# A change to a kernel

A Trainium2 kernel in Tile. Each change is traced through the code before it is run; then its result is given, and at the end why.

## The inputs

From the reference program:

~~~python
D_MODEL = 1024
BATCH = 1
SEQ = 1024
DEPTH = 1
SSM_EXPAND = 2
SSM_D_INNER = SSM_EXPAND * D_MODEL
SSM_HEAD_DIM = 64
SSM_HEADS = SSM_D_INNER // SSM_HEAD_DIM
SSM_GROUPS = 4
SSM_HEADS_PER_GROUP = SSM_HEADS // SSM_GROUPS
SSM_D_STATE = 128
SSM_CONV = 4
SSM_CHUNK = 128
SSM_BC_DIM = SSM_GROUPS * SSM_D_STATE
SSM_CONV_DIM = SSM_D_INNER + 2 * SSM_BC_DIM
SSM_NORM_GROUP = SSM_D_INNER // SSM_GROUPS
SSM_DT_MIN = 0.001
SSM_DT_MAX = 0.1
LRU_WIDTH = 1280
LRU_BLOCKS = 10
LRU_BLOCK = LRU_WIDTH // LRU_BLOCKS
LRU_CONV = 4
LRU_C = 8.0
FFN_HIDDEN = -(-8 * D_MODEL // (3 * 256)) * 256
RMS_EPS = 1e-6
N_GATES = 2 * D_MODEL
IN_PROJ_DIM = N_GATES + SSM_D_INNER + SSM_CONV_DIM + SSM_HEADS + 2 * LRU_WIDTH
IN_SPLITS = (
    N_GATES,
    N_GATES + SSM_D_INNER,
    N_GATES + SSM_D_INNER + SSM_CONV_DIM,
    N_GATES + SSM_D_INNER + SSM_CONV_DIM + SSM_HEADS,
    N_GATES + SSM_D_INNER + SSM_CONV_DIM + SSM_HEADS + LRU_WIDTH,
)
~~~

The reference program's inputs, by name, type and shape:

~~~text
x: float32 [1, 1024, 1024]
norm1_w: float32 [1, 1024]
w_in: float32 [1, 1024, 9760]
b_branch_gate: float32 [1, 2048]
ssm_conv_w: float32 [1, 4, 3072]
ssm_conv_b: float32 [1, 3072]
ssm_dt_bias: float32 [1, 32]
ssm_a_log: float32 [1, 32]
ssm_d: float32 [1, 32]
ssm_norm_w: float32 [1, 2048]
w_out_ssm: float32 [1, 2048, 1024]
lru_conv_w: float32 [1, 4, 1280]
lru_conv_b: float32 [1, 1280]
lru_w_r: float32 [1, 10, 128, 128]
lru_b_r: float32 [1, 1280]
lru_w_i: float32 [1, 10, 128, 128]
lru_b_i: float32 [1, 1280]
lru_lambda: float32 [1, 1280]
w_out_lru: float32 [1, 1280, 1024]
w_out: float32 [1, 1024, 1024]
norm2_w: float32 [1, 1024]
w_ffn_in: float32 [1, 1024, 5632]
w_ffn_out: float32 [1, 2816, 1024]
norm_f_w: float32 [1024]
~~~

## The kernel

This version passes the check below. Parts that the changes do not touch are left out, as marked.

~~~python
from contextlib import ExitStack
import concourse.bass as bass
import concourse.tile as tile
from concourse import mybir
from concourse.masks import make_identity
from concourse._compat import with_exitstack
F32 = mybir.dt.float32
F32R = mybir.dt.float32r
AF = mybir.ActivationFunctionType
ALU = mybir.AluOpType
PSUM = bass.MemoryType.PSUM
DRAM = bass.MemoryType.DRAM
P = 128
D = 1024
T = 1024
H = T // 2
KD = D // P
NH = 32
NG = 4
HPG = NH // NG
HD = 64
NCH = T // P
DIN = 2048
NLRU = 10
LRUW = NLRU * P
FF = 2816
NFF = FF // P
EPS = 1e-6
C_GATE = 0
C_Z = 2048
C_X = 4096
C_B = 6144
C_C = 6656
C_DT = 7168
C_LX = 7200
C_LG = 8480
PJ_GATE = 0
PJ_Z = 16
PJ_X = 32
PJ_B = 48
PJ_C = 52
PJ_LX = 56
PJ_LG = 66
PARAM_SIZES = dict(
    n1=8, gb=16, cw=24 * 4, cb=24, dsk=16, snw=16, lcw=10 * 4, lcb=10, lbr=10, lbi=10, lam=10, n2=8, nf=8,
)
PARAM_OFF = {}
# ... lines 48 to 51 left out
NPARAM = _o
WARM = 12
NUNIT = 22
NPART = 2
NLAST = NFF - 8 * NPART
@with_exitstack
def hybrid_block(ctx, tc, xT, w_in, w_dt, w_os, w_ol, w_o, w_fi, w_fo, w_fl, lru_w, params, heads, out):
    nc = tc.nc
    V, S, G, PE = nc.vector, nc.scalar, nc.gpsimd, nc.tensor
    const = ctx.enter_context(tc.tile_pool(name="const", bufs=1))
    wpool = ctx.enter_context(tc.tile_pool(name="wpool", bufs=2, reuse_waits="tile"))
    dram = ctx.enter_context(tc.tile_pool(name="dram", bufs=1, space=DRAM))
    def load(dst, src):
        nc.sync.dma_start(out=dst, in_=src)
    def store(dst, src):
        nc.sync.dma_start(out=dst, in_=src)
    pinned = {}
    def pin(ins):
        e = ins.ins.engine
        if e in pinned:
            tc.add_manual_dep(
                ins.ins,
                pinned[e],
                mybir.DependencyInfo(mybir.DependencyClass.NoSync, mybir.DependencyReason.DATA),
                reason="order",
            )
        pinned[e] = ins.ins.name
    def split(hi, lo, src):
        ins = S.copy(hi, src)
        V.tensor_tensor(lo, src, hi.bitcast(F32), op=ALU.subtract)
        return ins
    def split_scaled(hi, lo, src, col):
        S.activation(hi, src, AF.Copy, scale=col)
        V.scalar_tensor_tensor(lo, src, col, hi.bitcast(F32), op0=ALU.mult, op1=ALU.subtract)
    raw_gates = 4
    last_gates = 2
    early = 6
    late = 2
    order = [PJ_GATE + i for i in range(raw_gates)]
    def x_tiles(g, b):
        return [PJ_X + g * 4 + b * 2 + j for j in range(2)]
    def z_tiles(g, b):
        return [PJ_Z + g * 4 + b * 2 + j for j in range(2)]
# ... lines 95 to 97 left out
    for g in range(NG):
        n = 2 if g < 2 else 1
        fills[g, 0] = x_tiles(g, 1) + z_tiles(g, 0) + [PJ_GATE + gate_next + i for i in range(n)]
        gate_next += n
        if g < NG - 1:
            fills[g, 1] = [PJ_B + g + 1, PJ_C + g + 1] + x_tiles(g + 1, 0) + z_tiles(g, 1)
        else:
            fills[g, 1] = z_tiles(g, 1) + [PJ_GATE + i for i in range(gate_next, 16 - last_gates)]
        order += fills[g, 0] + fills[g, 1]
    for j in range(NLRU):
        order += [PJ_LX + j, PJ_LG + j]
    order += [PJ_GATE + i for i in range(16 - last_gates, 16)]
    wseq = [(w_in[f], KD) for f in order]
    wseq_in = len(wseq)
    wo_order = [list(range(KD)), [4, 0, 5, 1, 6, 2, 7, 3]]
    wseq += [(w_o[d], KD) for h in range(2) for d in wo_order[h]]
    wseq_out = len(wseq)
    wready = []
    wnext = [0]
    wstop = [wseq_in]
    def prefetch_w(parts=1):
        i = len(wready)
        if i == wstop[0]:
            return
        src, kt = wseq[i]
        raw = wpool.tile([P, kt, P], F32, name="raw", tag="raw", bufs=2)
        hi = wpool.tile([P, kt, P], F32R, name="whi", tag="whi")
        lo = wpool.tile([P, kt, P], F32R, name="wlo", tag="wlo")
        n = kt // parts
        for k in range(0, kt, n):
            load(raw[:, k : k + n], src[:, k : k + n])
            split(hi[:, k : k + n], lo[:, k : k + n], raw[:, k : k + n])
        wready.append((hi, lo))
    def next_w(n=1):
        i = wnext[0]
        wnext[0] = i + 1
        while len(wready) < min(i + 1 + n, wstop[0]):
            prefetch_w()
        w = wready[i]
        wready[i] = None
        return w
    def mm3(ps, wts, xs, ks=None):
        n = len(xs)
        for i in ks if ks is not None else range(n):
            wh, wl = wts(i)
            xh, xl = xs[i]
            PE.matmul(ps, wh, xh, start=i == 0, stop=False)
            PE.matmul(ps, wl, xh, start=False, stop=False)
            PE.matmul(ps, wh, xl, start=False, stop=i == n - 1)
    def rms_scale(dst, sq, ps, scale, eps):
        ps = ps[:, : sq.shape[-1]]
        PE.matmul(ps, ones, sq, start=True, stop=True)
        S.activation(dst, ps, AF.Sqrt, bias=eps, scale=scale)
        V.reciprocal(dst, dst)
    def rms_scale_soon(dst, parts, ps, scale, eps):
# ... lines 153 to 162 left out
        r = const.tile([P, 4], F32, name="rms", tag="rms", bufs=4)[:, :nb]
# ... lines 164 to 170 left out
    hcol = [slice(0, H), slice(H, T)]
    def unit(pool, dt_=F32R, name="un"):
        return pool.tile([P, 2, H], dt_, name=name, tag="un")
    def act_pair(pool, src):
        u = unit(pool)
        hi, lo = u[:, 0, :], u[:, 1, :]
        split(hi, lo, src)
        return hi, lo
    def temp(name="tm", dt_=F32):
        return tp.tile([P, H], dt_, name=name, tag="tm")
    def load_half(src, name="ld"):
        t_ = temp(name)
        load(t_, src)
        return t_
    par = const.tile([P, NPARAM], F32, name="par")
    load(par, params)
    prefetch_w(2)
    def pcol(name, i=0):
        o = PARAM_OFF[name] + i
        return par[:, o : o + 1]
    def psl(name):
        return par[:, PARAM_OFF[name] : PARAM_OFF[name] + PARAM_SIZES[name]]
    ident = const.tile([P, P], F32, name="ident")
    make_identity(nc, ident)
    ones = const.tile([P, P], F32, name="ones")
    V.memset(ones, 1.0)
    epst = const.tile([P, 2], F32, name="epst")
    V.memset(epst[:, 0:1], EPS)
    V.memset(epst[:, 1:2], 4.0 * EPS)
    tri = const.tile([P, P], F32, name="tri")
    G.memset(tri, 1.0)
    G.affine_select(out=tri, in_=tri, pattern=[[1, P]], compare_op=ALU.is_ge, fill=0.0, base=0, channel_multiplier=-1)
    ustr = const.tile([P, P], F32, name="ustr")
    G.memset(ustr, 1.0)
    G.affine_select(out=ustr, in_=ustr, pattern=[[-1, P]], compare_op=ALU.is_gt, fill=0.0, base=0, channel_multiplier=1)
    with tc.tile_pool(name="warm", bufs=1, space=PSUM) as wp_:
        wps = wp_.tile([P, P], F32, name="wps")
        for _ in range(WARM):
            PE.matmul(wps, ones, ones, start=True, stop=True)
    half = const.tile([P, 16 + 96 + 24 + 20], F32, name="half")
# ... lines 211 to 217 left out
    hb = const.tile([P, 2, NH], F32, name="hb")
    anat = const.tile([P, NH], F32, name="anat")
    lsp = const.tile([P, NLRU], F32, name="lsp")
    cc = const.tile([P, NLRU], F32, name="cc")
    ncc = const.tile([P, NLRU], F32, name="ncc")
    cs_d = dram.tile([2, P, P], F32, name="cs_d")
    ecs_d = dram.tile([2, P, P], F32, name="ecs_d")
    gate_d = [dram.tile([P, T], F32, name=f"gate_d{i}") for i in range(16)]
    yn_d = [dram.tile([P, T], F32, name=f"yn_d{i}") for i in range(16)]
    yl_d = [dram.tile([P, T], F32, name=f"yl_d{i}") for i in range(NLRU)]
    res_d = [dram.tile([P, T], F32, name=f"res_d{i}") for i in range(KD)]
    ty_d = [dram.tile([P, T], F32, name=f"ty_d{i}") for i in range(16)]
    tl_d = [dram.tile([P, T], F32, name=f"tl_d{i}") for i in range(8)]
    t_d = [dram.tile([P, T], F32, name=f"t_d{i}") for i in range(8 * NPART)]
    act_d = [dram.tile([P, T], F32, name=f"act_d{i}") for i in range(NFF)]
    def row(t_):
        return t_.rearrange("p a b -> p (a b)")
    def t_store(pool, src, dst, k, swap=False):
        u1, u2 = unit(pool, F32, "tu"), unit(pool, F32, "tu")
        for u, i in ((u1, k), (u2, k + 4)):
# ... lines 238 to 251 left out
    with ExitStack() as st1:
        cst = st1.enter_context(tc.tile_pool(name="cst", bufs=1, reuse_waits="tile", side="right"))
        dt = cst.tile([P, NCH, NH], F32, name="dt")
        cs = cst.tile([P, NCH, NH], F32, name="cs")
        dec = cst.tile([P, NCH, NH], F32, name="dec")
        etot = cst.tile([P, NCH, NH], F32, name="etot")
        hnp = st1.enter_context(tc.tile_pool(name="hnp", bufs=1, reuse_waits="tile", side="right"))
        pp = st1.enter_context(tc.tile_pool(name="pp", bufs=2, space=PSUM))
        hn = [
            [(hnp.tile([P, H], F32R, name=f"hnh{h}{k}"), hnp.tile([P, H], F32R, name=f"hnl{h}{k}")) for k in range(KD)]
            for h in range(2)
        ]
        def proj_tile():
            return pp.tile([P, T], F32, name="pj", tag="pj")
        st_dt = ExitStack()
        dtf = st_dt.enter_context(tc.tile_pool(name="dtp", bufs=1, reuse_waits="tile")).tile([P, T], F32, name="dtf")
        with tc.tile_pool(name="n1p", bufs=1, reuse_waits="tile") as n1p:
            xr = [[n1p.tile([P, H], F32, name=f"xr{h}{k}") for k in range(KD)] for h in range(2)]
            xw = [
                [
                    (n1p.tile([P, H], F32R, name=f"xh{h}{k}"), n1p.tile([P, H], F32R, name=f"xl{h}{k}"))
# ... lines 273 to 276 left out
            rs1 = [n1p.tile([P, H], F32, name=f"rs1{h}") for h in range(2)]
# ... lines 278 to 283 left out
            def parts(h, k):
# ... lines 285 to 292 left out
                else:
                    sq = n1p.tile([P, H], F32, name="sq1", bufs=3)
                    S.activation(sq, x, AF.Square)
                    G.tensor_tensor(rs1[h], rs1[h], sq, op=ALU.add)
            def raw_gate(ps, w, h):
                mm3(ps[:, hcol[h]], lambda k: (w[0][:, k, :], w[1][:, k, :]), xw[h])
            def raw_gate_out(i, ps, h):
                gt = n1p.tile([P, H], F32, name="sq1", bufs=3)
                V.tensor_tensor(gt, ps[:, hcol[h]], rs1[h], op=ALU.mult)
                S.activation(gt, gt, AF.Tanh, bias=hgb[:, i : i + 1], scale=0.5)
                store(gate_d[i][:, hcol[h]], gt)
            def normalise(h, ks):
                for k in ks:
                    V.scalar_tensor_tensor(xr[h][k], xr[h][k], pcol("n1", k), rs1[h], op0=ALU.mult, op1=ALU.mult)
                    S.copy(hn[h][k][0], xr[h][k])
                    (V if k % 2 else G).tensor_tensor(
                        hn[h][k][1], xr[h][k], hn[h][k][0].bitcast(F32), op=ALU.subtract
                    )
            def scale(h):
                rms_scale_soon(rs1[h], [rs1[h]], sp1.tile([P, H], F32, name="nps"), 1.0 / D, epst[:, 0:1])
            with tc.tile_pool(name="sps1", bufs=2, space=PSUM) as sp1:
                pss = [proj_tile(), proj_tile(), sp1.tile([P, T], F32, name="pj2", bufs=1)]
# ... lines 315 to 338 left out
            stack = const.tile([P, NH], F32, name="stack")
# ... lines 340 to 342 left out
            wdt = n1p.tile([P, KD, NH], F32, name="wdt")
            load(wdt, w_dt)
            ps = proj_tile()
            for h in range(2):
# ... lines 347 to 349 left out
                S.copy(dtf[:, hcol[h]], ps[:, hcol[h]])
        def project(done):
            wh, wl = next_w()
            ps = proj_tile()
            for h in range(2):
                for q in range(2):
# ... lines 356 to 363 left out
                    yield
        def project_now(done):
            for _ in project(done):
                pass
        load(hb, heads.rearrange("a h -> (a h)").partition_broadcast(P).rearrange("p (a h) -> p a h", a=2))
        flat = lambda t_: t_.rearrange("p c h -> p (c h)")
        with tc.tile_pool(name="spp", bufs=1, reuse_waits="tile") as spp, tc.tile_pool(
            name="spps", bufs=1, space=PSUM
        ) as spps:
            def softplus(dst, x, n, nm):
                e = spp.tile([P, n], F32, name=f"spe{nm}")
                z = spp.tile([P, n], F32, name=f"spz{nm}")
                w = spp.tile([P, n], F32, name=f"spw{nm}")
# ... lines 377 to 388 left out
            def dt_parts():
                pin(S.activation(anat, hb[:, 1, :], AF.Exp))
                dps = spps.tile([P, NCH, NH], F32, name="p0")
                for c in range(NCH):
                    PE.matmul(dps[:, c, :], dtf[:, c * P : (c + 1) * P], stack, start=True, stop=True)
                dtx = spp.tile([P, NCH, NH], F32, name="dtx")
                V.tensor_tensor(dtx, dps, hb[:, 0:1, :].to_broadcast([P, NCH, NH]), op=ALU.add)
                softplus(flat(dt), flat(dtx), NCH * NH, "d")
                dA = spp.tile([P, NCH, NH], F32, name="dA")
# ... lines 398 to 401 left out
                csT = spp.tile([P, 2, P], F32, name="csT")
                ecsT = spp.tile([P, 2, P], F32, name="ecsT")
                p4 = spps.tile([P, 2, P], F32, name="p0")
# ... lines 405 to 410 left out
                p1 = spps.tile([P, 256], F32, name="p1")
                PE.matmul(p1, tri, dAf, start=True, stop=True)
                S.copy(flat(cs), p1)
                p2 = spps.tile([P, 256], F32, name="p2")
                PE.matmul(p2, ustr, dAf, start=True, stop=True)
                S.activation(flat(dec), p2, AF.Exp)
                p3 = spps.tile([P, 256], F32, name="p1")
# ... lines 418 to 420 left out
            nlam = spp.tile([P, NLRU], F32, name="nlam")
# ... lines 422 to 425 left out
        st_dt.close()
        def conv(dst, ps, taps, bias):
            S.activation(dst, ps, AF.Identity, bias=bias, scale=taps[3])
            for s in (1, 2, 3):
                pin(
                    V.scalar_tensor_tensor(
                        dst[:, s:], ps[:, : T - s], taps[3 - s], dst[:, s:], op0=ALU.mult, op1=ALU.add
                    )
                )
        with ExitStack() as ssm:
            sp = ssm.enter_context(tc.tile_pool(name="ssm", bufs=2, reuse_waits="tile"))
            sps = ssm.enter_context(tc.tile_pool(name="sps", bufs=1, space=PSUM))
            def conv_silu(dst, ps, ch):
                conv(dst, ps, [hcw[:, ch * 4 + j : ch * 4 + j + 1] for j in range(4)], hcb[:, ch : ch + 1])
                th = sp.tile([P, T], F32, name="th", bufs=1)
                S.activation(th, dst, AF.Tanh)
                V.scalar_tensor_tensor(dst, th, 1.0, dst, op0=ALU.add, op1=ALU.mult)
            xs, zs, bc = {}, {}, {}
            def x_done(f):
                i = f - PJ_X
                k = (i // 4, i % 4 // 2)
                def done(ps):
                    if i % 2 == 0:
                        xs[k] = sp.tile([P, 2, T], F32, name="xs", bufs=4)
                    conv_silu(xs[k][:, i % 2, :], ps, i)
                return done
            def z_done(f):
                i = f - PJ_Z
                def done(ps):
                    z = zs[i] = sp.tile([P, T], F32, name="zs", bufs=3)
                    S.activation(z, ps, AF.Tanh, scale=0.5)
                    V.scalar_tensor_tensor(z, z, 1.0, ps, op0=ALU.add, op1=ALU.mult)
                return done
            def gate_done(f):
                i = f - PJ_GATE
                def done(ps):
                    gt = sp.tile([P, T], F32, name="gt", bufs=1)
                    S.activation(gt, ps, AF.Tanh, bias=hgb[:, i : i + 1], scale=0.5)
                    store(gate_d[i], gt)
                return done
            def b_done(f):
                g = f - PJ_B
                def done(ps):
                    Bf = sp.tile([P, T], F32, name="Bf", bufs=1)
                    conv_silu(Bf, ps, 16 + g)
                    bc[g] = [Bf, None]
                return done
            def transpose_b(g):
                Bt = [sp.tile([P, NCH, P], F32R, name=n, bufs=1) for n in ("Bth", "Btl")]
                bc[g][1] = Bt
                for q in range(2):
                    bps = sps.tile([P, 4, P], F32, name="tr")
                    for c in range(4):
                        PE.transpose(bps[:, c, :], bc[g][0][:, (q * 4 + c) * P : (q * 4 + c + 1) * P], ident)
                    split(Bt[0][:, q * 4 : q * 4 + 4, :], Bt[1][:, q * 4 : q * 4 + 4, :], bps)
            def c_done(f):
                g = f - PJ_C
                def done(ps):
                    Bf = bc[g][0]
                    Cf = sp.tile([P, T], F32, name="Cf")
                    conv_silu(Cf, ps, 20 + g)
                    CBm = sp.tile([P, NCH, P], F32, name="CBm")
                    for q in range(2):
                        cps = sps.tile([P, 4, P], F32, name="tr")
# ... lines 490 to 497 left out
            def fill_of(f):
                for base, d in ((PJ_C, c_done), (PJ_B, b_done), (PJ_X, x_done), (PJ_Z, z_done), (PJ_GATE, gate_done)):
                    if f >= base:
                        yield from project(d(f))
                        return
            def fill_all(fs):
                for f in fs:
                    yield from fill_of(f)
            def wide(t_, g, b, c, n):
                h0 = g * HPG + b * 4
                return t_[:, c, h0 : h0 + 4].unsqueeze(2).to_broadcast([P, 4, n])
            def fetch(g, b, c):
                h0 = (c % 4) * NH + g * HPG + b * 4
                csb = sp.tile([P, 4, P], F32, name="csb")
                load(csb, cs_d[c // 4, h0 : h0 + 4].unsqueeze(0).to_broadcast([P, 4, P]))
                ecsb = None
                if c > 0:
                    ecsb = sp.tile([P, 2, P], F32, name="ecsb", bufs=3)
# ... lines 516 to 521 left out
            def ahead(g, b, c, csb):
# ... lines 523 to 525 left out
                E = sp.tile([P, 4, P], F32, name="E", bufs=2)
# ... lines 527 to 532 left out
                xps = sps.tile([P, 2, P], F32, name="tr")
                for j in range(2):
                    PE.transpose(xps[:, j, :], x[:, j, cs_], ident)
                xdt = sp.tile([P, 4, HD], F32, name="xdt", bufs=2)
# ... lines 537 to 540 left out
                if c < NCH - 1:
                    full = sp.tile([P, 4, HD], F32, name="xdd", bufs=1)
                    xdd = [sp.tile([P, 4, HD], F32R, name=n) for n in ("xddh", "xddl")]
# ... lines 544 to 547 left out
            def chunk(g, b, c, St, xdt, xdd, E, ecsb):
# ... lines 549 to 551 left out
                yb = sps.tile([P, 2, 2, P], F32, name="yb", bufs=2)
# ... lines 553 to 556 left out
                if c < NCH - 1:
                    spt = sps.tile([P, 4, HD], F32, name="st")
                    mm3(spt, lambda k: (Bt[0][:, c, :], Bt[1][:, c, :]), [xdd])
                    Sn = sp.tile([P, 4, HD], F32, name="Sn")
# ... lines 561 to 583 left out
                if c > 0:
                    t1 = sp.tile([P, 2, P], F32, name="t1")
# ... lines 586 to 589 left out
            def gate_and_norm(g, b):
# ... lines 591 to 598 left out
                if b == 0:
                    accs[g] = sp.tile([P, T], F32, name="acc", bufs=1)
                acc = accs[g]
                for c in hcol:
# ... lines 603 to 609 left out
                    nps = sps.tile([P, H], F32, name="st")
# ... lines 611 to 659 left out
        sp1 = ctx.enter_context(tc.tile_pool(name="sp1", bufs=5, reuse_waits="tile"))
        ar0 = ctx.enter_context(tc.tile_pool(name="ar0", bufs=8, reuse_waits="tile"))
        with tc.tile_pool(name="lru", bufs=1, reuse_waits="tile", side="right") as lp, tc.tile_pool(
            name="lps", bufs=2, space=PSUM
        ) as lps:
            u_, gl_ = {}, {}
            def lx_done(j):
                def done(ps):
                    u = lp.tile([P, T], F32, name="u", bufs=2)
                    conv(u, ps, [pcol("lcw", j * 4 + i) for i in range(4)], pcol("lcb", j))
                    uh = lp.tile([P, T], F32R, name="uh")
                    ul = lp.tile([P, T], F32R, name="ul")
                    split(uh, ul, u)
                    u_[j] = u, uh, ul
                return done
            def lg_done(j):
                def done(ps):
                    gl = lp.tile([P, T], F32, name="gl")
                    S.activation(gl, ps, AF.Gelu_apprx_tanh)
                    gl_[j] = gl
                return done
            def lru_gates(j):
                u, uh, ul = u_.pop(j)
                raw = lp.tile([P, 2, P], F32, name="lraw", bufs=2)
                load(raw, lru_w[:, j])
                gw = lp.tile([P, 2, P], F32R, name="lwh", bufs=2)
                gl = lp.tile([P, 2, P], F32R, name="lwl", bufs=2)
                split(gw, gl, raw)
                th = []
                for q, bname in ((0, hbr), (1, hbi)):
                    gp = lps.tile([P, T], F32, name="gp", tag="gp")
                    for c in hcol:
                        mm3(gp[:, c], lambda k: (gw[:, q, :], gl[:, q, :]), [(uh[:, c], ul[:, c])])
                    t_ = lp.tile([P, T], F32, name=f"lth{q}", bufs=2 - q)
                    S.activation(t_, gp, AF.Tanh, bias=bname[:, j : j + 1], scale=0.5)
                    th.append(t_)
                a = lp.tile([P, T], F32, name="a", bufs=2)
                S.activation(a, th[0], AF.Exp, bias=cc[:, j : j + 1], scale=cc[:, j : j + 1])
                S.activation(th[0], th[0], AF.Tanh, bias=ncc[:, j : j + 1], scale=ncc[:, j : j + 1])
                a2 = lp.tile([P, T], F32, name="a2")
# ... lines 700 to 708 left out
            for j in range(NLRU):
                ts = [t_store(ar0, yn_d, ty_d, tys[j])] if j < 8 else []
                if j >= 6:
                    ts.append(t_store(ar0, yl_d, tl_d, j - 6, True))
                for t_ in ts:
                    next(t_)
                project_now(lx_done(j))
                project_now(lg_done(j))
                lru_gates(j)
                for t_ in ts:
                    for _ in t_:
                        pass
            def gate_done(i):
                def done(ps):
                    gt = lp.tile([P, T], F32, name="gl")
                    S.activation(gt, ps, AF.Tanh, bias=hgb[:, i : i + 1], scale=0.5)
                    S.dma_start(out=gate_d[i], in_=gt)
                return done
            for i in range(16 - last_gates, 16):
                project_now(gate_done(i))
    pb = ctx.enter_context(tc.tile_pool(name="pb", bufs=8, space=PSUM, reuse_waits="tile"))
    ar = ctx.enter_context(tc.tile_pool(name="ar", bufs=NUNIT, reuse_waits="tile"))
    br = ctx.enter_context(tc.tile_pool(name="br", bufs=6, reuse_waits="tile", side="right"))
    wq = ctx.enter_context(tc.tile_pool(name="wq", bufs=5, reuse_waits="tile", side="right"))
    keep = ctx.enter_context(tc.tile_pool(name="keep", bufs=1, reuse_waits="tile", side="right"))
    def bank():
        return pb.tile([P, H], F32, name="pbk", tag="pbk")
    def mm_act(ps, w, xs):
        mm3(ps, lambda k: (w[0][:, k, :], w[1][:, k, :]), xs)
    def temp2(name):
        return sp1.tile([P, H], F32, name=name, tag="ws1")
    def sumsq(acc, src, first):
        if first:
            S.activation(acc, src, AF.Square)
        else:
            sq = temp2("sq2")
            S.activation(sq, src, AF.Square)
            G.tensor_tensor(acc, acc, sq, op=ALU.add)
    blk = lambda t_: t_.rearrange("p (k c) -> p k c", c=P)
    def product(ps, w, xs, first, last):
        n = len(xs)
        for k in range(n):
            wh, wl = w[0][:, k, :], w[1][:, k, :]
            xh, xl = xs[k]
            PE.matmul(ps, wh, xh, start=first and k == 0, stop=False, skip_group_check=True)
            PE.matmul(ps, wl, xh, start=False, stop=False, skip_group_check=True)
            PE.matmul(ps, wh, xl, start=False, stop=last and k == n - 1, skip_group_check=True)
    N1, N2, N5, N3, N6, N7, N4 = range(7)
    CYC = 14
    events = {}
    def at(slot, f, *a):
        events.setdefault(slot, []).append((f, a))
    def run(slot):
        for f, a in events.pop(slot, ()):
            f(*a)
    def seven(c0_, act, tdf, w_of, out, pools=None, xpool=None, swap=False, done=None):
        pools = pools or {}
        wr, wop, xr_, xop, banks = {}, {}, {}, {}, {}
        def load_w(q, kh, g):
            if (q, kh) == (0, 0):
                t_ = wpool.tile([P, KD, P], F32, name="raw", tag="raw", bufs=2)
                t_ = t_.rearrange("p (a k) c -> p a k c", a=2)
            else:
                t_ = unit(pools.get((q, kh), ar), F32, "wr").rearrange("p a (k c) -> p a k c", c=P)
            for a in range(2):
                load(t_[:, a], w_of(q * 4 + 2 * g + a, kh))
            wr[q, kh, g] = t_
        def load_xop(n, kk):
            u = unit(xpool if xpool and n == N1 else ar, F32, "xr")
            src, o, h = {
                N2: (act, 4, 0), N5: (tdf, 0, 0), N3: (act, 4, 1), N1: (act, 0, 0),
                N6: (tdf, 4, 1), N7: (tdf, 0, 1), N4: (tdf, 4, 0),
            }[n]
            if swap and src is act:
                h = 1 - h
            for a in range(2):
                load(u[:, a], src[o + 2 * kk + a][:, hcol[h]])
            xr_[n, kk] = u
        def x_part(n, kk):
            hi, lo = (unit(xpool if xpool and n == N1 else ar, name=x) for x in ("xph", "xpl"))
            split(row(hi), row(lo), row(xr_.pop((n, kk))))
            xop.setdefault(n, []).extend((hi[:, a], lo[:, a]) for a in range(2))
        def w_sum(n, g):
            w = lambda q, kh: wr[q, kh, g]
            sub = lambda o, a, b: G.tensor_tensor(o, a, b, op=ALU.subtract)
            if n == 1:
                wr["s1", g] = unit(pools.get("s1", ar), F32, "ws").rearrange("p a (k c) -> p a k c", c=P)
                G.tensor_tensor(wr["s1", g], w(1, 0), w(1, 1), op=ALU.add)
            elif n == 2:
                sub(w(1, 0), w(0, 0), w(1, 0))
                sub(w(0, 0), wr["s1", g], w(0, 0))
            else:
                sub(w(0, 1), w(0, 1), w(0, 0))
        def w_part(n, g):
            key = {N2: (0, 1), N5: ("s1",), N3: (0, 1), N1: (0, 0), N6: (0, 0), N7: (1, 0), N4: (1, 1)}[n]
            hi, lo = (wpool.tile([P, 2, 4, P], F32R, name=x, tag=x) for x in ("whi", "wlo"))
            split(hi, lo, wr[(*key, g)])
            wop[n, g] = hi, lo
        def products(n, g):
            first, last = n in (N1, N2, N5), n in (N2, N3, N4)
            q, h = {N2: (0, 0), N5: (1, 1), N3: (0, 1), N1: (0, 0), N6: (0, 1), N7: (1, 1), N4: (1, 0)}[n]
            hi, lo = wop.pop((n, g))
            for a in range(2):
                p = 2 * g + a
                b = "x" if n == N2 else "v" if n in (N5, N3) else "u", p
                if first:
                    banks[b] = bank()
                product(banks[b], (hi[:, a], lo[:, a]), xop[n], first, last)
                d = q * 4 + p
                r, new = out(d, 1 - h if swap else h)
                if new and n in (N1, N5, N3, N4):
                    S.copy(r, banks[b])
                else:
                    V.tensor_tensor(r, r, banks[b], op=ALU.add)
                if done:
                    done(n, d)
        for g in range(2):
            at(c0_ - 4 + g, load_w, 0, 0, g)
            at(c0_ - 3 + g, load_w, 0, 1, g)
            at(c0_ - 2 + g, load_w, 1, 0, g)
            at(c0_ - 2 + g, load_w, 1, 1, g)
            for n in range(7):
                at(c0_ + 2 * n - 4 + g, load_xop, n, g)
                at(c0_ + 2 * n - 2 + g, x_part, n, g)
                at(c0_ + 2 * n + g - 1, w_part, n, g)
                at(c0_ + 2 * n + g, products, n, g)
            for n in range(1, 4):
                at(c0_ + n + g, w_sum, n, g)
        rank = {f: r for r, f in enumerate((load_w, load_xop, w_part, x_part, w_sum, products))}
        for s in events:
            events[s].sort(key=lambda e: rank.get(e[0], 0 if e[0] not in later else 9))
    later = set()
    res = []
    def out_res(i):
        def out(d, h):
            while len(res) < KD:
                res.append(unit(br if len(res) < 6 else wq, F32, "res"))
            return res[d][:, h, :], i == 0
        return out
    def load_gate(i):
        gt = unit(wq, F32, "gt")
        load(row(gt), gate_d[i])
        return gt
    def gate_res(d):
        gt = load_gate(d)
        V.scalar_tensor_tensor(row(res[d]), row(gt), 1.0, row(res[d]), op0=ALU.add, op1=ALU.mult)
    yo = []
    dw, dx = [], []
    def direct_load(i):
        t_ = wpool.tile([P, KD, P], F32, name="raw", tag="raw", bufs=2)
        for a in range(4):
            load(t_[:, 2 * a : 2 * a + 2], w_ol[i * 4 + a, :, 8:10])
        hi, lo = (wpool.tile([P, KD, P], F32R, name=x, tag=x) for x in ("whi", "wlo"))
        split(hi, lo, t_)
        dw.append((hi, lo))
    def direct_x(i):
        u = unit(ar0, F32, "dx")
        load(row(u), yl_d[8 + i])
        hi, lo = unit(ar0, name="dxh"), unit(ar0, name="dxl")
        split(row(hi), row(lo), row(u))
        dx.append((hi, lo))
    def direct(i):
        for a in range(4):
            yo.append(unit(ar0, F32, "yo"))
            for h in range(2):
                ps = bank()
                w = dw[i]
                product(
                    ps,
                    (w[0][:, 2 * a : 2 * a + 2], w[1][:, 2 * a : 2 * a + 2]),
                    [(x[0][:, h], x[1][:, h]) for x in dx],
                    True,
                    True,
                )
                S.copy(yo[-1][:, h, :], ps)
    mg = [[None] * KD for _ in range(2)]
    def merge(d, h):
        gt = temp2("gt")
        load(gt, gate_d[8 + d][:, hcol[h]])
        r, y = res[d][:, h, :], yo[d][:, h, :]
        V.scalar_tensor_tensor(y, gt, 1.0, y, op0=ALU.add, op1=ALU.mult)
        G.tensor_tensor(r, r, y, op=ALU.add)
        mg[h][d] = act_pair(ar, r)
    def merged(n, d):
        if n in (N2, N6, N7, N4):
            merge(d, int(n in (N2, N4)))
    DIR = 2 * CYC
    for i in range(2):
        seven(
            i * CYC,
            yn_d[8 * i : 8 * i + 8],
            ty_d[8 * i : 8 * i + 8],
            lambda d, kh, i=i: w_os[d, i, :, kh * 4 : kh * 4 + 4],
            out_res(i),
            xpool=ar0 if i == 0 else None,
        )
    seven(
        DIR + 4,
        yl_d[:8],
        tl_d,
        lambda d, kh: w_ol[d, :, kh * 4 : kh * 4 + 4],
        lambda d, h: (yo[d][:, h, :], False),
        swap=True,
        done=merged,
    )
    later |= {direct, gate_res}
    for i in range(2):
        at(DIR - 2 + i, direct_load, i)
        at(DIR - 2 + i, direct_x, i)
        at(DIR + 2 * i, direct, i)
    for d in range(KD):
        at(DIR + d, gate_res, d)
    for s in sorted(events):
        run(s)
    events.clear()
    pinned.clear()
    order = pin
    raws, wops = {}, {}
    def pair_load(n):
        raws[n] = []
        for q in range(2):
            raw = wpool.tile([P, KD, P], F32, name="raw", tag="raw", bufs=2)
            load(raw, w_fi[q * NFF + n])
            raws[n].append(raw)
    def pair_a1(n):
        hi = wpool.tile([P, KD, P], F32R, name="whi", tag="whi")
        lo = wpool.tile([P, KD, P], F32R, name="wlo", tag="wlo")
        order(split(hi, lo, raws[n][0]))
        wops[n] = {"a11": (hi[:, 0:4, :], lo[:, 0:4, :]), "a12": (hi[:, 4:8, :], lo[:, 4:8, :])}
    def pair_sums(n):
        g_, u_ = raws[n]
        s1 = sp1.tile([P, H], F32, name="ws1", tag="ws1")
        wops[n]["raw1"] = s1
        G.tensor_tensor(blk(s1), u_[:, 0:4, :], u_[:, 4:8, :], op=ALU.add)
        G.tensor_tensor(u_[:, 0:4, :], g_[:, 0:4, :], u_[:, 0:4, :], op=ALU.subtract)
        G.tensor_tensor(g_[:, 0:4, :], blk(s1), g_[:, 0:4, :], op=ALU.subtract)
        G.tensor_tensor(g_[:, 4:8, :], g_[:, 4:8, :], g_[:, 0:4, :], op=ALU.subtract)
    def pair_s1(n):
        hi, lo = (sp1.tile([P, H], F32R, name=x, tag="ws1") for x in ("ws1h", "ws1l"))
        order(split(hi, lo, wops[n].pop("raw1")))
        wops[n]["s1"] = blk(hi), blk(lo)
    def pair_s(n, q):
        hi, lo = unit(wq, name="wsh"), unit(wq, name="wsl")
        order(split(row(hi), row(lo), raws[n][q].rearrange("p k c -> p (k c)")))
        for i, name in enumerate((("s2", "s4"), ("s3", "a22"))[q]):
            wops[n][name] = blk(hi[:, i, :]), blk(lo[:, i, :])
    def t_parts(x, k, u1, u2, pool):
        V.tensor_tensor(u1[:, 0, :], u1[:, 1, :], u1[:, 0, :], op=ALU.subtract)
        V.tensor_tensor(u1[:, 1, :], u2[:, 1, :], u1[:, 1, :], op=ALU.subtract)
        V.tensor_tensor(u2[:, 1, :], u2[:, 1, :], u1[:, 0, :], op=ALU.subtract)
        V.tensor_tensor(u2[:, 0, :], u2[:, 0, :], u2[:, 1, :], op=ALU.subtract)
        for u, names in ((u1, ("t1", "t3")), (u2, ("t4", "t2"))):
            hi, lo = unit(pool, name="xth"), unit(pool, name="xtl")
            split(row(hi), row(lo), row(u))
            for i, name in enumerate(names):
                x[name][k] = hi[:, i, :], lo[:, i, :]
    wstop[0] = wseq_out
    rs2u = keep.tile([P, 2, H], F32, name="rs2")
    rs2 = [rs2u[:, h, :] for h in range(2)]
    x2 = {t: [None] * 4 for t in ("b11", "b21", "b22", "t1", "t2", "t3", "t4")}
    bn = [None] * KD
    for h in range(2):
        for i, d in enumerate(wo_order[h]):
            w = next_w()
            if h == 1 and i == KD - 2:
                pair_load(0)
            ps = bank()
            mm_act(ps, w, mg[h])
            if h == 1 and i == KD - 1:
                pair_a1(0)
                pair_sums(0)
                pair_s1(0)
            r = temp2("r")
            load(r, xT[d, :, hcol[h]])
            V.scalar_tensor_tensor(r, ps, 0.5, r, op0=ALU.mult, op1=ALU.add)
            store(res_d[d][:, hcol[h]], r)
            sumsq(rs2[h], r, i == 0)
            if h == 0:
                bn[d] = unit(br if d not in (0, 4) else wq, F32, "bn")
            b = bn[d][:, h, :]
            S.activation(b, r, AF.Copy, scale=pcol("n2", d))
# ... lines 990 to 992 left out
            elif d >= 4:
                x2["b22"][k] = act_pair(ar, b)
            else:
                t_parts(x2, k, bn[k], bn[k + 4], ar)
            if h == 1 and i == 0:
                rms_scale(rs2[0], rs2[0], bank(), 1.0 / D, epst[:, 0:1])
    pair_s(0, 0)
    def finish_pair(j, c0, c1):
        V.tensor_tensor(row(c0), row(c0), row(rs2u), op=ALU.mult)
        order(S.activation(row(c0), row(c0), AF.Silu))
        V.tensor_tensor(c1[:, 1, :], c1[:, 1, :], rs2[1], op=ALU.mult)
        V.tensor_tensor(row(c0), row(c0), row(c1), op=ALU.mult)
        store(act_d[j], row(c0))
    def first_pair():
        wo, x = wops[0], x2
        c0, c1 = unit(br, F32, "c0"), unit(br, F32, "c1")
        pu, px, pv, pw = bank(), bank(), bank(), bank()
        pair_load(1)
        product(pu, wo["a11"], x["b11"], True, False)
        product(px, wo["a12"], x["b21"], True, True)
        product(pv, wo["s4"], x["b22"], True, True)
        S.copy(c0[:, 0, :], pu)
        S.copy(c0[:, 1, :], pv)
        pair_s(0, 1)
        V.tensor_tensor(c0[:, 0, :], c0[:, 0, :], px, op=ALU.add)
        product(pw, wo["s1"], x["t1"], True, True)
        S.copy(c1[:, 1, :], pw)
        V.tensor_tensor(c0[:, 1, :], c0[:, 1, :], pw, op=ALU.add)
        product(pu, wo["s2"], x["t2"], False, False)
        pair_a1(1)
        V.tensor_tensor(c0[:, 1, :], c0[:, 1, :], pu, op=ALU.add)
        product(pu, wo["s3"], x["t3"], False, False)
        rms_scale(rs2[1], rs2[1], bank(), 1.0 / D, epst[:, 0:1])
        pair_sums(1)
        V.tensor_tensor(c1[:, 1, :], c1[:, 1, :], pu, op=ALU.add)
        pair_s1(1)
        product(pu, wo["a22"], x["t4"], False, True)
        V.tensor_tensor(c1[:, 0, :], pu, rs2[0], op=ALU.mult)
        pair_s(1, 0)
        pair_s(1, 1)
        finish_pair(0, c0, c1)
    def pair(n, nxt, pump):
        wo, x = wops.pop(n), x2
        raws.pop(n)
        c0, c1 = unit(br, F32, "c0"), unit(br, F32, "c1")
        prep = (lambda f, *a: f(nxt, *a)) if nxt is not None else (lambda f, *a: None)
        prep(pair_load)
        pu, pv, px = bank(), bank(), bank()
        product(pu, wo["a11"], x["b11"], True, False)
        order(S.copy(c0[:, 0, :], pu))
        pump()
        product(pv, wo["s1"], x["t1"], True, False)
        order(S.copy(c1[:, 1, :], pv))
        pump()
        product(pu, wo["s2"], x["t2"], False, False)
        order(S.copy(c0[:, 1, :], pu))
        prep(pair_a1)
        pump()
        product(px, wo["a12"], x["b21"], True, True)
        prep(pair_sums)
        V.tensor_tensor(c0[:, 0, :], c0[:, 0, :], px, op=ALU.add)
        pump()
        product(pu, wo["s3"], x["t3"], False, False)
        prep(pair_s1)
        V.tensor_tensor(c1[:, 1, :], c1[:, 1, :], pu, op=ALU.add)
        pump()
        product(pv, wo["s4"], x["b22"], False, True)
        V.tensor_tensor(c0[:, 1, :], c0[:, 1, :], pv, op=ALU.add)
        prep(pair_s, 0)
        pump()
        product(pu, wo["a22"], x["t4"], False, True)
        V.tensor_tensor(c1[:, 0, :], pu, rs2[0], op=ALU.mult)
        prep(pair_s, 1)
        pump()
        finish_pair(n, c0, c1)
    res = [None] * KD
    def load_res(d):
        res[d] = unit(br if d < 6 else wq, F32, "res2")
        load(row(res[d]), res_d[d])
    for i in range(NPART):
        seven(
            i * CYC,
            act_d[8 * i : 8 * i + 8],
            t_d[8 * i : 8 * i + 8],
            lambda d, kh, i=i: w_fo[d, :, i * 8 + kh * 4 : i * 8 + kh * 4 + 4],
            lambda d, h: (res[d][:, h, :], False),
            pools={"s1": wq, **({(1, 0): ar0} if i == 0 else {k: ar0 for k in ((0, 1), (1, 0), (1, 1))})},
        )
    for d in range(KD):
        at(-1 + d // 4, load_res, d)
        events[-1 + d // 4].insert(0, events[-1 + d // 4].pop())
    todo = []
    def pump():
        while todo:
            try:
                return next(todo[0])
            except StopIteration:
                todo.pop(0)
    def lead():
        for s in range(-4, 0):
            run(s)
            yield
    first_pair()
    for j in range(1, NFF):
        k = j - 6
        if 0 <= k < 8 * NPART and k % 8 < 4:
            todo.append(t_store(ar, act_d, t_d, k))
        if j == NFF - 1:
            todo.append(lead())
        pair(j, None if j == NFF - 1 else j + 1, pump)
    while todo:
        pump()
    wl, act = [], [[], []]
    def last_w(n):
        for i in range(len(wl), n):
            raw = sp1.tile([P, H], F32, name="wl", tag="ws1")
            load(raw, w_fl[i])
            wl.append(act_pair(ar, raw))
    def last_act(h, k):
        raw = sp1.tile([P, H], F32, name="al", tag="ws1")
        load(raw, act_d[8 * NPART + k][:, hcol[h]])
        act[h].append(act_pair(ar0 if h == 0 or k < 2 else ar, raw))
    s_end = NPART * CYC
    for k in range(NLAST):
        at(s_end - 5 + k // 2, last_act, 0, k)
    for i in range(3):
        at(s_end - 3 + i, last_w, i + 1)
    for s in range(s_end):
        run(s)
    nk = NLAST
    def w_last(d):
        def wts(k):
            b = d * nk + k
            c = slice(b % 4 * P, (b % 4 + 1) * P)
            return wl[b // 4][0][:, c], wl[b // 4][1][:, c]
        return wts
    def finish(t0, t1, acc, sq):
        c = slice(t0 % H, t0 % H + t1 - t0)
        h = t0 // H
        if t1 < T:
            rs = acc
            rms_scale_soon(rs, [acc], bank(), 1.0 / D, epst[:, 0:1])
        else:
            rs = bank()[:, : t1 - t0]
            rms_scale_soon(rs, [acc, sq], rs, 1.0 / D, epst[:, 0:1])
        for d in range(KD):
            yield
            V.tensor_tensor(res[d][:, h, c], res[d][:, h, c], rs, op=ALU.mult)
            store(out[d, :, t0:t1], res[d][:, h, c])
    ended = iter(())
# ... lines 1143 to 1170 left out
def _tiles(w, cols):
    import numpy as np
    k = w.shape[0] // P
    return np.stack([w[:, c : c + P].reshape(k, P, P).transpose(1, 0, 2) for c in cols])
def _cols(v):
    return v.reshape(-1, P).T
# ... lines 1177 to 1223 left out
def build(arrays):
    import concourse.bacc as _bacc
    nc = _bacc.Bacc("TRN2", target_bir_lowering=False, num_devices=1)
    args = {
        k: nc.dram_tensor(f"in_{k}", v.shape, mybir.dt.from_np(v.dtype), kind="ExternalInput").ap()
        for k, v in arrays.items()
    }
    out = nc.dram_tensor("out_0", (KD, P, T), F32, kind="ExternalOutput").ap()
    with tile.TileContext(nc) as tc:
        hybrid_block(tc, out=out, **args)
    return nc
def kernel(**inputs):
    import numpy as np
    from concourse.bass_utils import run_bass_kernel_spmd as _run
    arrays = {k: np.ascontiguousarray(v) for k, v in _layout(inputs).items()}
    nc = build(arrays)
    r = _run(nc, [{f"in_{k}": v for k, v in arrays.items()}], core_ids=[0])
    o = r.results[0]["out_0"]
    return np.ascontiguousarray(o.reshape(D, T).T).reshape(1, T, D)
~~~

## The check

Each version is built for the chip and then run in the instruction-level simulator with its race detector on. The run must end, and the outputs must be finite and agree with the reference within bounds. A version can fail by a data race, a semaphore race, a deadlock, NaN or inf, wrong values, a read of memory that it has not written, or a refusal by the build. The simulator fills memory that was never written with NaN and refuses most reads of bytes that still belong to an earlier tile. Tile gives a tile its slot at its first write; tiles of one tag take their slots in the order in which the code first writes them, while other ready work may be reordered; a deadlock over slots is found when the kernel is built.

## Change 1, to the kernel above

~~~diff
--- before.py
+++ after.py
@@ -62,7 +62,7 @@
     wpool = ctx.enter_context(tc.tile_pool(name="wpool", bufs=2, reuse_waits="tile"))
     dram = ctx.enter_context(tc.tile_pool(name="dram", bufs=1, space=DRAM))
     def load(dst, src):
-        nc.sync.dma_start(out=dst, in_=src)
+        return nc.sync.dma_start(out=dst, in_=src)
     def store(dst, src):
         nc.sync.dma_start(out=dst, in_=src)
     pinned = {}
@@ -84,7 +84,7 @@
         S.activation(hi, src, AF.Copy, scale=col)
         V.scalar_tensor_tensor(lo, src, col, hi.bitcast(F32), op0=ALU.mult, op1=ALU.subtract)
     raw_gates = 4
-    last_gates = 2
+    last_gates = 4
     early = 6
     late = 2
     order = [PJ_GATE + i for i in range(raw_gates)]
@@ -761,7 +761,7 @@
     def run(slot):
         for f, a in events.pop(slot, ()):
             f(*a)
-    def seven(c0_, act, tdf, w_of, out, pools=None, xpool=None, swap=False, done=None):
+    def seven(c0_, act, tdf, w_of, out, pools=None, xpool=None, swap=False, done=None, more=None):
         pools = pools or {}
         wr, wop, xr_, xop, banks = {}, {}, {}, {}, {}
         def load_w(q, kh, g):
@@ -771,7 +771,7 @@
             else:
                 t_ = unit(pools.get((q, kh), ar), F32, "wr").rearrange("p a (k c) -> p a k c", c=P)
             for a in range(2):
-                load(t_[:, a], w_of(q * 4 + 2 * g + a, kh))
+                pin(load(t_[:, a], w_of(q * 4 + 2 * g + a, kh)))
             wr[q, kh, g] = t_
         def load_xop(n, kk):
             u = unit(xpool if xpool and n == N1 else ar, F32, "xr")
@@ -782,7 +782,7 @@
             if swap and src is act:
                 h = 1 - h
             for a in range(2):
-                load(u[:, a], src[o + 2 * kk + a][:, hcol[h]])
+                pin(load(u[:, a], src[o + 2 * kk + a][:, hcol[h]]))
             xr_[n, kk] = u
         def x_part(n, kk):
             hi, lo = (unit(xpool if xpool and n == N1 else ar, name=x) for x in ("xph", "xpl"))
@@ -813,10 +813,12 @@
                 b = "x" if n == N2 else "v" if n in (N5, N3) else "u", p
                 if first:
                     banks[b] = bank()
-                product(banks[b], (hi[:, a], lo[:, a]), xop[n], first, last)
                 d = q * 4 + p
+                product(banks[b], (hi[:, a], lo[:, a]), xop[n], first, last and more is None)
+                if last and more:
+                    product(banks[b], *more(d, 1 - h if swap else h), False, True)
                 r, new = out(d, 1 - h if swap else h)
-                if new and n in (N1, N5, N3, N4):
+                if n in new:
                     S.copy(r, banks[b])
                 else:
                     V.tensor_tensor(r, r, banks[b], op=ALU.add)
@@ -834,7 +836,7 @@
                 at(c0_ + 2 * n + g, products, n, g)
             for n in range(1, 4):
                 at(c0_ + n + g, w_sum, n, g)
-        rank = {f: r for r, f in enumerate((load_w, load_xop, w_part, x_part, w_sum, products))}
+        rank = {f: r for r, f in enumerate((load_xop, load_w, w_part, x_part, w_sum, products))}
         for s in events:
             events[s].sort(key=lambda e: rank.get(e[0], 0 if e[0] not in later else 9))
     later = set()
@@ -842,23 +844,21 @@
     def out_res(i):
         def out(d, h):
             while len(res) < KD:
-                res.append(unit(br if len(res) < 6 else wq, F32, "res"))
-            return res[d][:, h, :], i == 0
+                res.append(unit(br if len(res) < 6 else ar, F32, "res"))
+            return res[d][:, h, :], (N1, N5, N3, N4) if i == 0 else ()
         return out
-    def load_gate(i):
-        gt = unit(wq, F32, "gt")
-        load(row(gt), gate_d[i])
-        return gt
     def gate_res(d):
-        gt = load_gate(d)
-        V.scalar_tensor_tensor(row(res[d]), row(gt), 1.0, row(res[d]), op0=ALU.add, op1=ALU.mult)
+        for h in range(2):
+            gt = temp2("gt")
+            load(gt, gate_d[d][:, hcol[h]])
+            V.scalar_tensor_tensor(res[d][:, h], gt, 1.0, res[d][:, h], op0=ALU.add, op1=ALU.mult)
     yo = []
     dw, dx = [], []
     def direct_load(i):
         t_ = wpool.tile([P, KD, P], F32, name="raw", tag="raw", bufs=2)
         for a in range(4):
             load(t_[:, 2 * a : 2 * a + 2], w_ol[i * 4 + a, :, 8:10])
-        hi, lo = (wpool.tile([P, KD, P], F32R, name=x, tag=x) for x in ("whi", "wlo"))
+        hi, lo = (unit(wq, name=x).rearrange("p a (k c) -> p (a k) c", c=P) for x in ("dwh", "dwl"))
         split(hi, lo, t_)
         dw.append((hi, lo))
     def direct_x(i):
@@ -867,20 +867,18 @@
         hi, lo = unit(ar0, name="dxh"), unit(ar0, name="dxl")
         split(row(hi), row(lo), row(u))
         dx.append((hi, lo))
-    def direct(i):
-        for a in range(4):
+    def two(d, h):
+        w, a = dw[d // 4], d % 4
+        return (w[0][:, 2 * a : 2 * a + 2], w[1][:, 2 * a : 2 * a + 2]), [(x[0][:, h], x[1][:, h]) for x in dx]
+    def out_yo(d, h):
+        while len(yo) <= d:
             yo.append(unit(ar0, F32, "yo"))
-            for h in range(2):
-                ps = bank()
-                w = dw[i]
-                product(
-                    ps,
-                    (w[0][:, 2 * a : 2 * a + 2], w[1][:, 2 * a : 2 * a + 2]),
-                    [(x[0][:, h], x[1][:, h]) for x in dx],
-                    True,
-                    True,
-                )
-                S.copy(yo[-1][:, h, :], ps)
+        return yo[d][:, h, :], (N1, N3, N4)
+    def direct():
+        for d in range(4, KD):
+            ps = bank()
+            product(ps, *two(d, 0), True, True)
+            S.copy(out_yo(d, 0)[0], ps)
     mg = [[None] * KD for _ in range(2)]
     def merge(d, h):
         gt = temp2("gt")
@@ -903,21 +901,22 @@
             xpool=ar0 if i == 0 else None,
         )
     seven(
-        DIR + 4,
+        DIR + 1,
         yl_d[:8],
         tl_d,
         lambda d, kh: w_ol[d, :, kh * 4 : kh * 4 + 4],
-        lambda d, h: (yo[d][:, h, :], False),
+        out_yo,
         swap=True,
         done=merged,
+        more=two,
     )
     later |= {direct, gate_res}
     for i in range(2):
         at(DIR - 2 + i, direct_load, i)
         at(DIR - 2 + i, direct_x, i)
-        at(DIR + 2 * i, direct, i)
+    at(DIR, direct)
     for d in range(KD):
-        at(DIR + d, gate_res, d)
+        at(DIR + 1 + d // 2, gate_res, d)
     for s in sorted(events):
         run(s)
     events.clear()
@@ -1014,20 +1013,26 @@
         S.copy(c0[:, 0, :], pu)
         S.copy(c0[:, 1, :], pv)
         pair_s(0, 1)
-        V.tensor_tensor(c0[:, 0, :], c0[:, 0, :], px, op=ALU.add)
         product(pw, wo["s1"], x["t1"], True, True)
         S.copy(c1[:, 1, :], pw)
+        product(pu, wo["s2"], x["t2"], False, True)
+        V.tensor_tensor(c0[:, 0, :], c0[:, 0, :], px, op=ALU.add)
+        py = bank()
+        product(py, wo["s3"], x["t3"], True, True)
         V.tensor_tensor(c0[:, 1, :], c0[:, 1, :], pw, op=ALU.add)
-        product(pu, wo["s2"], x["t2"], False, False)
         pair_a1(1)
+        pair_sums(1)
+        rms_scale(rs2[1], rs2[1], bank(), 1.0 / D, epst[:, 0:1])
         V.tensor_tensor(c0[:, 1, :], c0[:, 1, :], pu, op=ALU.add)
-        product(pu, wo["s3"], x["t3"], False, False)
-        rms_scale(rs2[1], rs2[1], bank(), 1.0 / D, epst[:, 0:1])
-        pair_sums(1)
+        S.copy(c1[:, 0, :], py)
+        V.tensor_tensor(c1[:, 1, :], c1[:, 1, :], py, op=ALU.add)
+        pair_s1(1)
+        pz = bank()
+        product(pz, wo["a22"], x["t4"], True, True)
         V.tensor_tensor(c1[:, 1, :], c1[:, 1, :], pu, op=ALU.add)
-        pair_s1(1)
-        product(pu, wo["a22"], x["t4"], False, True)
-        V.tensor_tensor(c1[:, 0, :], pu, rs2[0], op=ALU.mult)
+        V.tensor_tensor(c1[:, 0, :], c1[:, 0, :], pu, op=ALU.add)
+        V.tensor_tensor(c1[:, 0, :], c1[:, 0, :], pz, op=ALU.add)
+        V.tensor_tensor(c1[:, 0, :], c1[:, 0, :], rs2[0], op=ALU.mult)
         pair_s(1, 0)
         pair_s(1, 1)
         finish_pair(0, c0, c1)
@@ -1068,19 +1073,18 @@
     res = [None] * KD
     def load_res(d):
         res[d] = unit(br if d < 6 else wq, F32, "res2")
-        load(row(res[d]), res_d[d])
+        pin(load(row(res[d]), res_d[d]))
     for i in range(NPART):
         seven(
             i * CYC,
             act_d[8 * i : 8 * i + 8],
             t_d[8 * i : 8 * i + 8],
             lambda d, kh, i=i: w_fo[d, :, i * 8 + kh * 4 : i * 8 + kh * 4 + 4],
-            lambda d, h: (res[d][:, h, :], False),
+            lambda d, h: (res[d][:, h, :], ()),
             pools={"s1": wq, **({(1, 0): ar0} if i == 0 else {k: ar0 for k in ((0, 1), (1, 0), (1, 1))})},
         )
     for d in range(KD):
-        at(-1 + d // 4, load_res, d)
-        events[-1 + d // 4].insert(0, events[-1 + d // 4].pop())
+        at(-2 + d // 4 * 3, load_res, d)
     todo = []
     def pump():
         while todo:
~~~

### Trace

1. Hunks in order.
 - `load` returns its instruction.
 - `last_gates` goes 2→4, altering `order`, `fills[3, 1]` and the closing gate loop.
 - `seven` gains `more`; its weight and operand loads are pinned on the sync queue.
 - `products` adds a `two` product to a group's last bank; `new` becomes a tuple of product names.
 - `load_xop` sorts ahead of `load_w`.
 - `res[6:8]` moves from `wq` to `ar`; gates come in halves from `ws1`.
 - `direct_load` keeps its split in `wq` units instead of `whi`/`wlo`, but still loads through tag `raw`.
 - `direct` now covers d=4..7 on half 0, once, at slot `DIR`.
 - The third `seven` starts at `DIR + 1` instead of `DIR + 4`; `gate_res` moves.
 - `first_pair` uses banks `py` and `pz` instead of accumulating all in `pu`.
 - `load_res` is pinned and moves to slots -2 and 1.

2. `last_gates = 4`. Are all 16 gates still produced? `fills[3, 1]` stops at index 12, and both the tail of `order` and the final loop use `range(12, 16)`. Gates 0..3 are raw, the g loop takes 2+2+1+1 = 6 (indices 4..9 if `gate_next` starts at 4; its initialisation is not printed), and 10, 11 fall in `fills[3, 1]`. Count and order agree on the printed lines.

3. `first_pair` arithmetic. `pu` = a11·b11, copied to c0[0], and later + s2·t2. c0[0] adds px. c0[1] = s4·b22 + s1·t1 + pu. c1[1] = pw + py + pu, which equals the old pw plus (pu with s3·t3). c1[0] = py + pu + pz, then times rs2[0]. These are the old sums. `py` and `pz` both start with `True`, so each gets its own clear in its own bank. Each vector add has one PSUM input, which is legal. The `pu` group is closed by `product(pu, wo["s2"], x["t2"], False, True)`, after the copy out; Tile orders those same-tensor accesses. No fault here.

4. `products` with `more`: is each half of `yo` written before it is added to? q,h with swap: N1 gives d 0..3, half 1; N2 the same; N5 gives d 4..7, half 0; N3 gives d 0..3, half 0; N6 the same; N7 gives d 4..7, half 0; N4 gives d 4..7, half 1. `out_yo` copies on N1, N3 and N4, and `direct` copies d 4..7 half 0 first, so N5 adds to written bytes. Each of the four quarters gets exactly one `two` contribution: N2, N3, N4 and `direct`. The values hold if the instructions can all run.

5. Now slots. `DIR = 2 * CYC` = 28, so the third `seven` has c0_ = 29. `at(c0_ - 4 + g, load_w, 0, 0, g)` puts the (0,0) weights at slots 25 (g=0) and 26 (g=1). Only this key takes `wpool.tile(..., tag="raw", bufs=2)`. Call these tiles A0 and A1. `at(DIR - 2 + i, direct_load, i)` stays at 26 and 27; each also takes a `raw` tile, D0 and D1. Before the change c0_ was 32, so A0 and A1 came at 28 and 29, after D0 and D1.

6. Which comes first within slot 26? The sort runs inside `seven`. The `direct_load` events are appended after the third `seven` call, with no later sort, so they sit at the end of slots 26 and 27. First-write order on `raw` is therefore A0 (25), A1 (26), D0 (26), D1 (27). The preceding `raw` tiles, from the second `seven` (c0_ = 14, loads at 10 and 11), have their last reads at slots 14+8-1+g = 21 and 22, so A0 and A1 can take the two slots.

7. When do A0 and A1 free? Question: is (0,0) finished early? `N1, N2, N5, N3, N6, N7, N4 = range(7)`, so N1=0 and N6=4. `w_part` reads key (0,0) for N1 and for N6; `w_sum` 2 rewrites it in place and `w_sum` 3 reads it. The last read is `w_part(N6, g)` at c0_+8+g-1 = 36 and 37. So D0 must wait for `w_part(N6, 0)` and D1 for `w_part(N6, 1)`.

8. Could `w_part(N6, ...)` run ahead without the direct weights? It writes new `whi`/`wlo` tiles, two slots each. In the third `seven` the order is N1 g0, g1, N2 g0, g1, N5 g0, g1, N3 g0, g1, N6 g0, g1. N6 g0 is the ninth. Its slot frees only when N3 g0's or N3 g1's products have read their tile, and by the same chain products of N1 must have run first.

9. Do N1's products need the direct weights? Not as operands. But `direct` runs at slot 28, before `products(N1, 0)` at 29, and takes four `pbk` tiles through `bank()`. Each is first written by `product(ps, *two(d, 0), True, True)` with d = 4..7, so with `dw[1]`, the split of D1. Tiles of one tag are first written in code order, so N1's `u` banks cannot get their first write before the direct banks do. N1's matmuls thus wait for D1.

10. Is there a way round without that bank order? N2 at slots 31 and 32 is a last product, so its banks need `two(0..3, 1)`, which reads `dw[0]`, the split of D0, before they are read out. N3 at 35 and 36 likewise needs `two(0..3, 0)`. `out_yo` is only filled after those. With 8 banks, N1 `u` would hold 4 and N2 `x` 4 that wait for D0, and N5 `v` needs more, so the chain still closes through D0.

11. The cycle: D1's load needs A1's `raw` slot; A1 is freed by `w_part(N6, 1)`; that needs `whi` slots freed by N1's and later products; N1's banks follow the direct banks; those need `dw[1]`, the split of D1. Reordering ready work cannot break it, since every link is a data dependency, a slot release or a tag order. Moving dw's split to `wq` removed only the `whi` demand, not the `raw` one.

12. Remaining places, briefly. The pinned sync loads only add queue order, following trace order. `load_res` at -2 covers d 0..3, run in `lead`, and at slot 1 covers d 4..7; the first use of d ≥ 4 is N5 at slot 4, later. Rank order there is fixed by appending. The half-gate in `gate_res` writes `gt` by `load` before its read. Space: `res[6:8]` swaps pools of existing fixed depth, and the two dw pairs use existing `wq` units, so no pool grows.

13. Weighing: the arithmetic closes, including the rewritten `first_pair`. The `raw` ordering fault is certain on every schedule, because both two-deep slots are taken by tiles whose release lies behind the loads queued after them. It should be met at build, when slots are allocated, before any simulation. The forecast is a deadlock over the `raw` slots.

Verdict before the run: it deadlocks (chance of passing: 5 in 100).

### Result

The version deadlocked.

~~~text
DeadlockException: Deadlock detected!
Tile raw_9609 (needed by I-9610, InstDMACopy from kernel.py::65) is waiting for a slot of tag 'raw' (without tag= or offset=, a tile's tag is its name) of pool 'wpool' (bufs=2); all of that tag's slots are held by raw_9567, raw_9606.
Tile whi_9792 (needed by I-9794, InstTensorCopy from kernel.py::80) is waiting for a slot of tag 'whi' (without tag= or offset=, a tile's tag is its name) of pool 'wpool' (bufs=2); all of that tag's slots are held by whi_9690, whi_9741.
Tile gt_10224 (needed by I-10225, InstDMACopy from kernel.py::65) is waiting for a slot of tag 'ws1' of pool 'sp1' (bufs=5); all of that tag's slots are held by gt_10204, gt_9877, gt_9904, gt_9957, gt_9984.
If the tiles on a line above must be live at the same time, raise bufs= for their tag or give some of them another tag.
  line 1243, in kernel: nc = build(arrays)
  line 1236, in build: with tile.TileContext(nc) as tc:
~~~

## Trying a fix

Steps 5 to 7 found it: `raw_9609` is D0, and `raw_9567` and `raw_9606` are A0 and A1. The direct loads must precede slot 25. Step 12 missed `ar0`: four `dx` units plus eight `yo` exceed its 8 slots, so `yo` needs shorter lives.

~~~diff
--- before.py
+++ after.py
@@ -853,5 +853,5 @@
             load(gt, gate_d[d][:, hcol[h]])
             V.scalar_tensor_tensor(res[d][:, h], gt, 1.0, res[d][:, h], op0=ALU.add, op1=ALU.mult)
-    yo = []
+    yo = {}
     dw, dx = [], []
     def direct_load(i):
@@ -872,7 +872,7 @@
         return (w[0][:, 2 * a : 2 * a + 2], w[1][:, 2 * a : 2 * a + 2]), [(x[0][:, h], x[1][:, h]) for x in dx]
     def out_yo(d, h):
-        while len(yo) <= d:
-            yo.append(unit(ar0, F32, "yo"))
-        return yo[d][:, h, :], (N1, N3, N4)
+        if (d // 2, h) not in yo:
+            yo[d // 2, h] = unit(ar0, F32, "yo")
+        return yo[d // 2, h][:, d % 2, :], (N1, N3, N4)
     def direct():
         for d in range(4, KD):
@@ -884,5 +884,5 @@
         gt = temp2("gt")
         load(gt, gate_d[8 + d][:, hcol[h]])
-        r, y = res[d][:, h, :], yo[d][:, h, :]
+        r, y = res[d][:, h, :], out_yo(d, h)[0]
         V.scalar_tensor_tensor(y, gt, 1.0, y, op0=ALU.add, op1=ALU.mult)
         G.tensor_tensor(r, r, y, op=ALU.add)
@@ -913,5 +913,5 @@
     later |= {direct, gate_res}
     for i in range(2):
-        at(DIR - 2 + i, direct_load, i)
+        at(DIR - 5 + i, direct_load, i)
         at(DIR - 2 + i, direct_x, i)
     at(DIR, direct)
~~~

D0 and D1 load at slots 23 and 24, after the second `seven` frees `raw` and before A0; their splits hold four of five `wq` units. Keyed by pair and half, `yo` holds at most four units: N2's merge frees two before N3 writes two more. With `dx` that is exactly 8. By recount `ar` peaks at exactly 22, with `res[6:8]` and `mg` included. Left-out lines and these tight counts are the remaining risk. Chance of passing: 82 in 100.

The patched version passed the check.

The run confirms that the patched version builds and passes the check; it was not run on a chip. The patch cures the fault and keeps `more`, `two` and `DIR + 1`. It gives up only the later slot of the direct loads. "The direct loads must precede slot 25" is too strict: at the end of slot 25, before A1 at 26, would do by count. The moved loads and the `yo` edits were not run apart, so the need for the `yo` edits rests on the code alone.

## Why change 1 failed

By the check's slot rule, a tile that is freed at once may not queue behind tiles that fill its tag and are freed only through it. Before the change c0_ was 32, so the direct tiles came first and were free once split.

The `ar0` rule is a count of lives. The old `direct` finished with `dx` before the third `seven` added to `yo`. With `more`, `dx` lives until N4's products, and d 4..7 hold four whole `yo` units from `direct` on. The first write of `yo[0]`, N1's copy, would wait for `dx`; N4 adds into the same `u` banks that this copy must first read, which closes a second cycle. It follows from the code and did not show in the message.

On a chip. The build stops while the instructions are being ordered, so no program exists and nothing reaches a chip.

The trace in hindsight. Steps 5 to 7 and 9 decided it; their slots recount correctly. One link is too strict: step 7's wait of D1 for `w_part(N6, 1)`, repeated in step 11 as "D1's load needs A1's `raw` slot". D0's own slot is free once it is split, so D1 could follow D0 in the slot that A0 gives up; the cycle still closes, because `w_part(N6, 0)` lies behind `dw[1]` as well.

Step 10 is false in "`out_yo` is only filled after those": `direct` writes d 4..7 at slot 28, and N1 copies half 1 of d 0..3 at slots 29 and 30, before the N2 products at 31 and 32. The `raw` cycle does not rest on it.

Step 12 is wrong to clear the space by "no pool grows": it checked pool sizes but not lives in `ar0`. Step 4 left open "if the instructions can all run".

Step 2 rests on the start of `gate_next`, which is left out, and says so. The rewritten `first_pair`, `last_gates = 4` and the pinned loads stand unaltered in the patched version, so its pass settles them for the check.

To carry over. When a stage is moved earlier among stages that share a small tag, list the first writes of that tag by slot and the last read of each tile, and check that the long-lived tiles that now precede one on which their own release depends still leave it a slot. When a change makes an operand live longer, count again every tile that shares its tag in that pool.
